# A change to a kernel

A Trainium2 kernel in raw Bass. Each change is traced through the code before it is run; then its result is given, and at the end why.

## The inputs

From the reference program:

~~~python
D_MODEL = 1024
BATCH = 1
SEQ = 256
DEPTH = 2
N_A_LAYERS = DEPTH // 2
N_B_LAYERS = DEPTH - N_A_LAYERS
MIX_W = D_MODEL
MEM_LEN = 256
MEM_HEADS = 4
MEM_HEAD_DIM = 64
MEM_W = MEM_HEADS * MEM_HEAD_DIM
SEQ_MIX_W = MIX_W - MEM_W
HGRN_EXPAND = 128
HGRN_HEADS = SEQ_MIX_W // HGRN_EXPAND
HGRN_DK = HGRN_EXPAND
HGRN_DV = SEQ_MIX_W // HGRN_HEADS
HGRN_CHUNK = 64
SB_HEAD_DIM = 64
SB_HEADS = SEQ_MIX_W // SB_HEAD_DIM
SB_BLOCK = 128
A_IN_W = 4 * SEQ_MIX_W + MEM_W
B_IN_W = SEQ_MIX_W + MEM_W
N_GROUPS = 4
EXPERTS_PER_GROUP = 4
N_EXPERTS = N_GROUPS * EXPERTS_PER_GROUP
TOP_K_IN_GROUP = 2
D_EXPERT = 256
DEEPNORM_ALPHA = (2 * DEPTH) ** 0.25
DEEPNORM_BETA = (8 * DEPTH) ** -0.25
LN_EPS = 1e-5
RMS_EPS = 1e-6
DEPTH_2 = 1
N_MIXERS = 2
N_ATTN_LAYERS = (DEPTH_2 + N_MIXERS - 1) // N_MIXERS
N_SSM_LAYERS = DEPTH_2 // N_MIXERS
ATTN_HEAD_DIM = 64
ATTN_HEADS = D_MODEL // ATTN_HEAD_DIM
Q_BLOCK = 128
SSM_EXPAND = 2
SSM_D_INNER = SSM_EXPAND * D_MODEL
SSM_HEAD_DIM = 64
def setup_inputs(seed=0):
    out = dict(first_inputs(seed))
    for name, value in second_inputs(seed + 1).items():
        if name != "x":
            out[name + "_2"] = value
    return out
def setup_inputs(seed=0):
    import zlib
    import numpy as np
    out = dict(_drawn_inputs(seed))
    spreads = {}
    factors = {'mem': 3.185,
     'a_gnorm': 8.0,
     'w_mem_kv': 3.141,
     'b_group': 8.0,
     'b_router': 8.0,
     'ln_mix_b_2': 2.844,
     'ffn_conv_b_2': 8.0,
     'ln_ffn_b_2': 2.956,
     'ple_b_gate_2': 24.108}
    for name, (base, spread) in spreads.items():
        noise = np.random.default_rng([zlib.crc32(name.encode()), seed]).standard_normal(out[name].shape)
        drawn = base * np.exp(spread * noise) if base else spread * noise
        out[name] = __import__('jax').numpy.asarray(drawn.astype(out[name].dtype))
    for name, factor in factors.items():
        out[name] = (out[name] * factor).astype(out[name].dtype)
    return out
~~~

## The kernel

This version passes the check below. Parts that the changes do not touch are left out, as marked.

~~~python
import math
from contextlib import ExitStack
import concourse.bass as bass
from concourse import mybir
F32 = mybir.dt.float32
F32R = mybir.dt.float32r
I32 = mybir.dt.int32
I8 = mybir.dt.int8
ALU = mybir.AluOpType
ACT = mybir.ActivationFunctionType
AX = mybir.AxisListType.X
P = 128
D = 1024
T = 256
TB = T // P
KC = D // P
SEQ_W = 768
MEM_W = 256
# ... lines 19 to 25 left out
FFN = 2816
FC = FFN // P
ALPHA = 4 ** 0.25
ALPHA_2 = 2 ** 0.25
# ... lines 30 to 34 left out
HALF = 2048
RING = 4
AHEAD = 3
# ... lines 38 to 44 stand in the diff
_at = 0
for _name, _k in _sizes:
    AT[_name] = _at
    _at += _k
HALVES = _at
GROUP_ORDER = [("G", 0, 0), ("G", 0, 1), ("G", 1, 0), ("G", 1, 1), ("G", 2, 0), ("G", 2, 1), ("D", 0, 0),
               ("G", 3, 0), ("G", 3, 1), ("D", 1, 0), ("D", 2, 0), ("D", 3, 0)]
G_AT = {0: 0, 1: 2, 2: 4, 3: 7}
# ... lines 53 to 58 stand in the diff
    UNITS[name] = (h, n, banks, who)
    _order.append(name)
# ... lines 61 to 64 left out
for _j, _w in enumerate("aaa"):
    _unit(f"A_IG{_j}", AT["A_IG"] + 2 * _j, 2, [[2, 3], [0, 1], [2, 3]][_j], _w)
# ... lines 67 to 76 stand in the diff
    _unit(_name, AT["B_KQ"] + _j, 1, [(3, 0, 1, 0, 1, 0, 1)[_j]], "v")
_unit("O10", AT["O1"], 4, [0, 1], "v")
# ... lines 79 to 86 left out
def drained_by(name, who):
    upto = _order[:_order.index(name) + 1]
    return sum(who in UNITS[u][3] for u in upto)
def free_waits(name):
    i = _order.index(name)
    last = {}
# ... lines 93 to 98 left out
        self.eng, self.sem, self.n, self.dyn = eng, sem, 0, None
# ... lines 100 to 114 left out
def build(nc, a, out, FAST_LIMIT=P):
    ctx = ExitStack()
    with ctx:
# ... lines 118 to 120 left out
        def sem(name):
            if name not in sems:
                sems[name] = ctx.enter_context(nc.semaphore(name))
            return sems[name]
        raw = sb("raw", [P, RING, HALF])
        w_hi = sb("w_hi", [P, RING, HALF], F32R)
        w_lo = sb("w_lo", [P, RING, HALF], F32R)
        x_res = sb("x_res", [P, TB, D])
        xt_hi = sb("xt_hi", [P, KC, T], F32R)
        xt_lo = sb("xt_lo", [P, KC, T], F32R)
        mixed = sb("mixed", [P, TB, D])
        gain = sb("gain", [P, 2, D])
        mt_hi = sb("mt_hi", [P, KC, T], F32R)
        mt_lo = sb("mt_lo", [P, KC, T], F32R)
# ... lines 135 to 139 left out
        mem_v = sb("mem_v", [P, 2, TB, MEM_W])
        ident = sb("ident", [P, P])
        ident_r = sb("ident_r", [P, P], F32R)
        zeros_r = sb("zeros_r", [P, P], F32R)
        ones = sb("ones", [P, P])
        neg_ones = sb("neg_ones", [P, P])
        before = sb("before", [P, P])
        upto = sb("upto", [P, P])
# ... lines 148 to 156 left out
        f_w = sb("f_w", [P, KC, 2, 16], F32R)
# ... lines 158 to 173 left out
        psum = ctx.enter_context(nc.psum_tensor("psum", [P, 8, 512], F32))
# ... lines 175 to 185 left out
        bias_sb, bias_fox = ar(1536, P), ar(1664, P)
# ... lines 187 to 193 stand in the diff
        hi_split = sem("hi_split")
        lo_split = sem("lo_split")
        half_used = sem("half_used")
        drained_a, drained_v = sem("drained_a"), sem("drained_v")
        tr_done, tr_hi, tr_lo = sem("tr_done"), sem("tr_hi"), sem("tr_lo")
# ... lines 199 to 205 left out
        def _(sp):
# ... lines 207 to 209 left out
            def fm(w, col):
                v = w.rearrange("(k p) n -> p k n", p=P)[:, :, col:col + 256]
                return lambda r: [(r.rearrange("p (k n) -> p k n", k=8)[:, 4 * i:4 * i + 4, :],
                                   v[:, 4 * i:4 * i + 4, :]) for i in range(2)]
# ... lines 214 to 221 left out
            def put(make):
                nonlocal h
                if h >= RING:
                    sp.wait_ge(lo_split, h - RING + 1)
                send(h % RING, make(raw[:, h % RING, :]))
                h += 1
# ... lines 228 to 246 left out
            def gains(g, b, n):
                if n:
                    sp.wait_ge(ln_done, 2 * n)
                for i, v in enumerate((g, b)):
# ... lines 251 to 260 stand in the diff
            for j in range(3):
                for half in range(2):
                    put(tm(wa, 2 * SEQ_W + 512 * j, half))
# ... lines 264 to 269 stand in the diff
                        put(tm(a["w_kv_shared"], SEQ_W, half))
                    put(fm(a["w_kv_shared"], SEQ_W + 512))
# ... lines 272 to 276 left out
                    for half in range(2):
                        for j in range(2):
                            put(tm(a["w_o"][1], 512 * j, half))
                else:
# ... lines 281 to 288 stand in the diff
                gains(a["ln_ffn_g"][layer], a["ln_ffn_b"][layer], 2 * layer + 1)
# ... lines 290 to 296 left out
            for half in range(2):
# ... lines 298 to 304 stand in the diff
                .then_inc(sem("pl_bias_in"), 16)
# ... lines 306 to 317 left out
            for n in range(2 * TB):
                sp.wait_ge(sem("result"), n + 1)
                b, cs = n // 2, slice(512 * (n % 2), 512 * (n % 2) + 512)
                sp.dma_start(out_v[:, b, cs], x_res[:, b, cs]).then_inc(out_in, 16)
            sp.wait_ge(out_in, 16 * 2 * TB)
# ... lines 323 to 329 stand in the diff
            pool.memset(before[:], 1.0)
# ... lines 331 to 403 left out
        ff_a = ar(2048, FC, T)
# ... lines 405 to 411 stand in the diff
            return (STEPS - 1) * p + min(i + 1, STEPS - 1)
# ... lines 413 to 420 left out
        def of_block(v, b):
            return v[:, :, P * b:P * b + P].rearrange("p (c k) t -> p c k t", c=2)
        def turned(b):
            return psum[:, 2 * b:2 * b + 2, :].rearrange("p c (k t) -> p c k t", t=P)
# ... lines 425 to 456 left out
        def _(pe):
            def mm(o, l, r, start, stop, skip=False):
                return pe.matmul(o, l, r, start=start, stop=stop, skip_group_check=skip)
            def free(name):
                for u in free_waits(name):
                    for who, s in (("a", drained_a), ("v", drained_v)):
                        if who in UNITS[u][3]:
                            pe.wait_ge(s, drained_by(u, who))
            def passes(hi, lo, whi, wlo):
                return ((hi, whi), (hi, wlo), (lo, whi))
            def nothing(share):
                pass
# ... lines 469 to 481 stand in the diff
                            last = mm(psum[:, bank, T * c:T * c + T], w, x, c == 0 and k == 0 and i == 0,
                                      c == 1 and k == KC - 1 and i == 2, skip=True)
                        if (c, k) == (1, KC - 1):
                            last.then_inc(half_used, 1)
                        after((KC * c + k + 1) / (2 * KC))
            def tm256(name, xh, xl, after=nothing):
# ... lines 488 to 498 stand in the diff
                                  b == 0 and k == 0 and i == 0, b == 1 and k == KC - 1 and i == 2, skip=True)
                    if (b, k) == (1, KC - 1):
                        last.then_inc(half_used, 1)
                    after((KC * b + k + 1) / (2 * KC))
            def tm_half(h, half, banks, xh, xl, after=nothing):
                pe.wait_ge(lo_split, h + 1)
                wh, wl = (w_half(h, w).rearrange("p (k n) -> p k n", k=4) for w in (w_hi, w_lo))
                for b in range(TB):
                    for kk in range(4):
                        k = 4 * half + kk
                        ts = slice(P * b, P * b + P)
# ... lines 510 to 525 left out
            def turn(s, src, chunk0, n=4):
                if s >= 2:
                    pe.wait_ge(tr_lo, s - 1)
                bank = 4 + 2 * (s % 2)
                for c in range(n):
                    for b in range(TB):
                        k = chunk0 + c
                        last = pe.transpose(psum[:, bank + c // 2, T * (c % 2) + P * b:T * (c % 2) + P * b + P],
                                            src[:, b, P * k:P * k + P], ident[:])
                last.then_inc(tr_done, 1)
            def turn_block(s, n, b):
                pe.wait_ge(tr_lo, s)
# ... lines 538 to 549 stand in the diff
            pe.wait_ge(mem_in, 16)
# ... lines 551 to 554 left out
            pe.wait_ge(tr_lo, 4)
# ... lines 556 to 623 left out
            for p in range(3):
                for hh in range(2):
                    h = 2 * p + hh
                    cs = slice(P * h, P * h + P)
                    for b in range(TB):
                        o = psum[:, p, (2 * hh + b) * P:(2 * hh + b) * P + P]
                        last = mm(o, hS[:, 2 * h + b, :], mixed[:, b, cs], True, b == 0)
# ... lines 631 to 640 stand in the diff
                pe.wait_ge(sem("mixed_ready"), 2 * layer + 4 if layer else 2)
                turn(s, mixed, 0)
                pe.wait_ge(sem("mixed_ready"), 2 * layer + 4)
                turn(s + 1, mixed, 4)
                for b in range(TB):
                    free(f"O{layer}{b}")
                    for half in range(2):
                        split_ready(s + half)
                        for j in range(2):
                            last = tm_block(base + 2 * half + j, half, b, 2 * b + j, xt_hi, xt_lo)
                    if b == 0:
# ... lines 652 to 659 stand in the diff
                if b:
                    last.then_inc(sem("logits_t"), 1)
# ... lines 662 to 668 left out
            def start_sums(c):
                for b in range(TB):
                    for i, x in enumerate((mt_hi, mt_lo)):
                        at = D * b + 512 * c
                        mm(psum[:, 2 * b + c, :], ident_r[:], x[:].rearrange("p k t -> p (k t)")[:, at:at + 512],
                           i == 0, False, skip=True)
            def experts(layer):
# ... lines 676 to 698 stand in the diff
                mm(psum[:, 5, 4:8], ones[:], og[:, 0:4], True, False)
                mm(psum[:, 5, 4:8], before[:], og[:, 4:8], False, True)
# ... lines 701 to 709 stand in the diff
# ... lines 710 to 828 left out
                for q in range(4):
                    last = mm(psum[:, q, :], zeros_r[:], zeros_row, False, True, skip=True)
# ... lines 831 to 846 stand in the diff
                fm_half(name, xt_hi, xt_lo)
            pe.wait_ge(drained_a, drained_by("B_V0", "a"))
            pe.wait_ge(drained_v, drained_by("B_Q2", "v"))
# ... lines 850 to 886 left out
            def product(u):
# ... lines 888 to 893 left out
                for hh in range(2):
                    o = psum[:, slot(u) + hh, 384:512]
                    w = b_a[:, p % 2, hh, :]
                    cs = slice(64 * (2 * p + hh), 64 * (2 * p + hh) + 64)
# ... lines 898 to 901 left out
            def pipeline(n, scores, middle, product):
                for u in range(3):
                    scores(u)
                for u in range(n):
                    middle(u)
                    if u:
                        product(u - 1)
                        if u + 2 < n:
# ... lines 910 to 926 stand in the diff
# ... lines 927 to 932 left out
            mm(psum[:, 5, 16:32], upto[:], c_f[:, 1, :], False, True).then_inc(sem("c_sum"), 1)
# ... lines 934 to 968 left out
            def fox_out(p):
                pe.wait_ge(sem("fox_pt"), p + 1)
                for hh in range(2):
                    o = psum[:, slot(p) + hh, 384:512]
                    w = c_pt[:, p % 2, hh, :]
                    cs = slice(64 * (2 * p + hh), 64 * (2 * p + hh) + 64)
                    mm(o[:, 0:64], w[:, 0:P], mixed[:, 0, cs], True, True)
                    mm(o[:, 64:128], w[:, P:T], mixed[:, 0, cs], True, False)
                    last = mm(o[:, 64:128], w[:, T:384], mixed[:, 1, cs], False, True)
# ... lines 978 to 1006 stand in the diff
                    fm_products(h + q, 2 * (j % 2) + q, xt_hi, xt_lo)
# ... lines 1008 to 1011 left out
# ... lines 1012 to 1032 stand in the diff
        def _(act):
            own = Tally(act, sem("act_own"))
            done = [0]
            def fn(o, i, f, **kw):
                return act.activation(o, i, f, **kw)
            def round_to(upto):
                while done[0] < min(upto, HALVES):
                    h = done[0]
                    act.wait_ge(raw_in[h % RING], 32 * (h // RING + 1))
                    if h >= RING:
                        act.wait_ge(half_used, h - RING + 1)
                    fn(w_half(h, w_hi), w_half(h, raw), ACT.Copy).then_inc(hi_split, 1)
                    done[0] += 1
            def used(h):
                round_to(h + 1 + AHEAD)
# ... lines 1048 to 1060 stand in the diff
            act.dma_start(small_w[:, 0:2, :], a["r_weights"]).then_inc(small_in, 16)
            act.dma_start(small_w[:, 2, 0:128], a["f_weights"]).then_inc(small_in, 16)
            act.dma_start(r_bias[:], a["r_bias"].rearrange("(o l) e -> o l e", o=1).to_broadcast([P, 2, 20]))\
                .then_inc(small_in, 16)
            act.dma_start(f_bias[:], a["attn_b_f_2"].to_broadcast([P, 16])).then_inc(small_in, 16)
# ... lines 1066 to 1072 stand in the diff
            act.wait_ge(small_in, 80)
# ... lines 1074 to 1148 left out
            def experts(layer):
                base, e0 = AT[f"E{layer}"], 16 * layer
                s = {n: sem(f"{n}{layer}") for n in MOE_SEMS}
# ... lines 1152 to 1169 stand in the diff
                fn(rt[:, 104:112], rt[:, 104:112], ACT.Exp).then_inc(sem("expert_exp"), 1)
# ... lines 1171 to 1241 left out
                            group(i, q, False)
# ... lines 1243 to 1254 stand in the diff
                kind, p = B_UNITS[u]
# ... lines 1256 to 1276 left out
            def pipeline(n, first, second):
                for u in range(3):
                    first(u)
                for u in range(n):
                    second(u)
# ... lines 1282 to 1295 stand in the diff
            fn(f2, f2, ACT.Ln, bias=1.0).then_inc(sem("f_soft2"), 1)
# ... lines 1297 to 1301 left out
            fn(c_rows[:, P:384], psum[:, 6, 0:T], ACT.Copy).then_inc(sem("c_split"), 1)
# ... lines 1303 to 1316 left out
            def fox_pt(p):
                act.wait_ge(sem("fox_turned"), p + 1)
                if p >= 2:
# ... lines 1320 to 1332 stand in the diff
                def at(n, per):
# ... lines 1334 to 1336 left out
                else:
                    hh = h + 3
                    act.wait_ge(raw_in[hh % RING], at(32 * (hh // RING + 1), 32))
# ... lines 1340 to 1364 left out
            def row_round(j):
# ... lines 1366 to 1368 left out
                fn(mt_hi[:, q:q + 2, :].rearrange("p k t -> p (k t)"), ff_a[:, 2 * j:2 * j + 2, :]
                   .rearrange("p k t -> p (k t)"), ACT.Copy).then_inc(sem("fa_hi"), 1)
            act.wait_ge(sem("ff_free"), FC // 2 + 1)
# ... lines 1372 to 1374 left out
            act.wait_ge(sem("ff_free"), FC // 2 + 2)
            for j in range(FC // 2):
# ... lines 1377 to 1385 stand in the diff
        @block.vector
        def _(dve):
            own = Tally(dve, sem("dve_own"))
            done = [0]
            def split_half(h, up):
                dve.wait_ge(hi_split, up)
                return dve.tensor_tensor(w_half(h, w_lo), w_half(h, raw), w_half(h, w_hi).bitcast(F32),
                                         ALU.subtract).then_inc(lo_split, 1)
            def split_to(upto):
                while done[0] < min(upto, HALVES):
                    h = done[0]
                    if h >= RING:
                        dve.wait_ge(half_used, h - RING + 1)
                    split_half(h, h + 1)
                    done[0] += 1
            def used(h):
                split_to(h + 1 + AHEAD)
                dve.wait_ge(half_used, h + 1)
            def rest(o, whole, hi):
                return dve.tensor_tensor(o, whole, hi.bitcast(F32), ALU.subtract)
            def split_set(s, n=4):
# ... lines 1407 to 1413 stand in the diff
                flat = "p k t -> p (k t)"
                rest(lo[:, c0:c0 + n, :].rearrange(flat),
# ... lines 1416 to 1423 stand in the diff
                if scale is None:
                    ins = dve.tensor_copy(dst, src)
                else:
                    ins = dve.tensor_scalar(dst, src, scale, None, ALU.mult)
                ins.then_inc(drained_v, 1)
            def pair(v, p):
                return v[:, 2 * p:2 * p + 2, :].rearrange("p h t -> p (h t)")
            dve.wait_ge(consts, 1)
# ... lines 1432 to 1438 stand in the diff
            dve.wait_ge(small_h, 1)
# ... lines 1440 to 1575 left out
            for p in range(3):
# ... lines 1577 to 1586 left out
                for h in ((), (0, 1), (2, 3))[p]:
# ... lines 1588 to 1594 stand in the diff
                    cs = slice(512 * c, 512 * c + 512)
# ... lines 1596 to 1616 left out
                for b in range(TB):
# ... lines 1618 to 1621 left out
                    else:
# ... lines 1623 to 1627 left out
                        if n % 2 == 0:
                            dve.nop().then_inc(drained_v, 1)
# ... lines 1630 to 1632 left out
                    dve.wait_ge(gain_in, 32 * (n + 1))
                    scale(b)
# ... lines 1635 to 1640 stand in the diff
                def ready(b):
# ... lines 1642 to 1648 stand in the diff
                        dve.wait_ge(half_used, h + 4)
                return ready
            def summed(ready, value):
                return lambda b: dve.wait_ge(ready, value) if b == 0 else None
# ... lines 1653 to 1667 left out
            def route(layer):
                def x_rest():
# ... lines 1670 to 1677 stand in the diff
# ... lines 1678 to 1683 left out
                dve.nop().then_inc(sem("group_ready"), 1)
# ... lines 1685 to 1687 left out
# ... lines 1688 to 1695 stand in the diff
# ... lines 1696 to 1717 left out
            def experts(layer):
# ... lines 1719 to 1785 left out
# ... lines 1786 to 1796 stand in the diff
# ... lines 1797 to 1836 left out
# ... lines 1837 to 1849 stand in the diff
# ... lines 1850 to 1898 left out
# ... lines 1899 to 1907 stand in the diff
# ... lines 1908 to 1954 left out
                     mt_hi[:, q:q + 2, :].rearrange("p k t -> p (k t)")).then_inc(sem("fa_lo"), 1)
# ... lines 1956 to 1963 left out
            def downed(b):
                if b == 0:
# ... lines 1966 to 1973 stand in the diff
                if b:
                    dve.wait_ge(half_used, AT["PG"] + 2 * j + 2)
# ... lines 1976 to 1979 left out
            def gate_out(n):
                b, j = n // 2, n % 2
                cs = slice(512 * j, 512 * j + 512)
                dve.wait_ge(sem("pl_gate"), n + 1)
                own.link(dve.tensor_tensor(pl_s[:, n, :], pl_s[:, n, :], psum[:, 4 + 2 * b + j, :], ALU.mult))
                dve.tensor_tensor(x_res[:, b, cs], x_res[:, b, cs], pl_s[:, n, :], ALU.add)\
# ... lines 1986 to 1994 stand in the diff
# ... lines 1995 to 2020 left out
~~~

## The check

Each version is built for the chip and then run in the instruction-level simulator with its race detector on. The run must end, and the outputs must be finite and agree with the reference within bounds. A version can fail by a data race, a semaphore race, a deadlock, NaN or inf, wrong values, a read of memory that it has not written, or a refusal by the build. The simulator fills memory that was never written with NaN and refuses most reads of bytes that still belong to an earlier tile. The race detector takes semaphore waits and drains, with what follows from them, as order. Queue order serves between TensorE's matmuls and transposes, except in the row-tile case below; on another engine it does not order a compute instruction's write after an earlier compute instruction's read, whatever the distance. It also counts as data races, when nothing orders them, two engines on one PSUM bank and 32-partition quadrant, reads included; two matmuls from different row tiles of one tiling mode into one bank and quadrant; and two Pool instructions in which different Q7 cores both read or both write the same 16 partitions, the cores being counted from each operand's start partition. A wait on an engine's compute instruction covers its earlier compute instructions. Most reads of SBUF or PSUM bytes last written under another tensor's name are refused, padding included.

## Change 1, to the kernel above

~~~diff
--- before.py
+++ after.py
@@ -38,7 +38,7 @@
 LEVELS = (64, 32, 16, 8, 4, 2, 1)
 STEPS = len(LEVELS) + 2
 _sizes = [("A_F", 3), ("A_Q", 3), ("A_IG", 6), ("A_QM", 1), ("MK0", 1), ("MV0", 1),
-          ("O0", 4), ("MK1", 1), ("MV1", 1), ("E0", 48), ("B_V", 3), ("B_KQ", 7),
+          ("MV1", 1), ("O0", 4), ("MK1", 1), ("E0", 48), ("B_V", 3), ("B_KQ", 7),
           ("O1", 4), ("E1", 48),
           ("C_V", 4), ("C_QK", 8), ("O2", 4), ("PP", 1), ("UP", 22), ("DN", 11), ("PG", 4)]
 AT = {}
@@ -53,6 +53,7 @@
 D_AT = {0: 6, 1: 9, 2: 10, 3: 11}
 PER_G = len(GROUP_ORDER)
 START = 2
+SETS = {"x": 0, "mem": 2, "O0": 4, "L0": 6, "L1": 10, "O1": 14, "L2": 16, "L3": 20, "O2": 24, "p": 26, "L4": 27, "L5": 31}
 UNITS = {}
 _order = []
 def _unit(name, h, n, banks, who):
@@ -67,10 +68,10 @@
 _unit("A_QM", AT["A_QM"], 1, [0], "a")
 _unit("MK0", AT["MK0"], 1, [1], "a")
 _unit("MV0", AT["MV0"], 1, [2], "a")
+_unit("MV1", AT["MV1"], 1, [3], "a")
 _unit("O00", AT["O0"], 4, [0, 1], "v")
 _unit("O01", AT["O0"], 4, [2, 3], "v")
 _unit("MK1", AT["MK1"], 1, [4], "a")
-_unit("MV1", AT["MV1"], 1, [7], "a")
 _unit("B_V0", AT["B_V"], 2, [0, 2], "av")
 _unit("B_V1", AT["B_V"] + 2, 1, [1], "v")
 for _j, _name in enumerate(("B_K0", "B_Q0", "B_QM", "B_K1", "B_Q1", "B_K2", "B_Q2")):
@@ -187,7 +188,7 @@
         logits_t = ar(8192, T)
         pl_bias = ar(7680, D)
         raw_in = [sem(f"raw_in{i}") for i in range(RING)]
-        x_in, mem_in, small_in, gain_in = sem("x_in"), sem("mem_in"), sem("small_in"), sem("gain_in")
+        mem_in, small_in, gain_in = sem("mem_in"), sem("small_in"), sem("gain_in")
         p_in, gnorm_in, c_moved, out_in = sem("p_in"), sem("gnorm_in"), sem("c_moved"), sem("out_in")
         consts = sem("consts")
         consts_r = sem("consts_r")
@@ -251,10 +252,17 @@
                     sp.dma_start(gain[:, i, :], v.rearrange("(o d) -> o d", o=1).to_broadcast([P, D]))\
                         .then_inc(gain_in, 16)
             wa = a["a_w_in"][0]
-            for j in range(3):
+            first = fm(wa, SEQ_W)(raw[:, 0, :])
+            sp.dma_start(*first[0]).then_inc(sem("first_in"), 16)
+            sp.dma_start(*first[1]).then_inc(raw_in[0], 16)
+            sp.nop().then_inc(raw_in[0], 16)
+            h = 1
+            for c in range(2):
+                cs = slice(512 * c, 512 * c + 512)
+                sp.dma_start(x_res[:, :, cs], a["x"][0].rearrange("(b p) d -> p b d", p=P)[:, :, cs])\
+                    .then_inc(sem(f"x_in{c}"), 16)
+            for j in range(1, 3):
                 put(fm(wa, SEQ_W + 256 * j))
-                if j == 0:
-                    sp.dma_start(x_res[:], a["x"][0].rearrange("(b p) d -> p b d", p=P)).then_inc(x_in, 16)
             sp.dma_start(mixed[:], a["mem"][0].rearrange("(b p) d -> p b d", p=P)).then_inc(mem_in, 16)
             for j in range(3):
                 put(fm(wa, 256 * j))
@@ -264,6 +272,7 @@
             put(fm(wa, 4 * SEQ_W))
             for half in range(2):
                 put(fm(a["w_mem_kv"][0], MEM_W * half))
+            put(fm(a["w_mem_kv"][1], MEM_W))
             for layer in range(2):
                 if layer:
                     for half in range(2):
@@ -281,8 +290,7 @@
                     for half in range(2):
                         for j in range(2):
                             put(tm(a["w_o"][0], 512 * j, half))
-                    for half in range(2):
-                        put(fm(a["w_mem_kv"][1], MEM_W * half))
+                    put(fm(a["w_mem_kv"][1], 0))
                     sp.wait_ge(sem("mixed_ready"), 4)
                 gains(a["ln_mix_g"][layer], a["ln_mix_b"][layer], 2 * layer)
                 experts(layer)
@@ -298,7 +306,7 @@
                 for j in range(2):
                     put(tm(a["attn_w_out_2"][0], 512 * j, half))
             put(rows(a["ple_w_proj_2"][0], 0))
-            sp.wait_ge(tr_done, 18)
+            sp.wait_ge(tr_done, SETS["O2"] + 2)
             sp.dma_start(mixed[:, :, 0:256], a["p_2"][0, 0].rearrange("(b p) d -> p b d", p=P)).then_inc(p_in, 16)
             gains(a["ln_mix_g_2"][0], a["ln_mix_b_2"][0], 4)
             sp.dma_start(pl_bias, a["ple_b_gate_2"][0].rearrange("(o d) -> o d", o=1).to_broadcast([P, D]))\
@@ -323,7 +331,7 @@
         @block.gpsimd
         def _(pool):
             own = Tally(pool, sem("pool_own"))
-            pool.memset(zeros_r[:].bitcast(F32), 0.0)
+            pool.memset(zeros_r[:].bitcast(F32), 0.0).then_inc(sem("zeros_set"), 1)
             pool.memset(ident[:], 0.0)
             pool.memset(ones[:], 1.0)
             pool.memset(neg_ones[:], -1.0)
@@ -405,7 +413,7 @@
         pl_s = ar(0, 4, 512)
         ex_s = ar(0, 2, 2, 256)
         ex_h = ar(1024, 2, 2, 256)
-        A_HALVES = list(range(AT["A_IG"], AT["O0"]))
+        A_HALVES = list(range(AT["A_IG"], AT["MV1"]))
         N_STEPS = 3 * STEPS
         def decayed(st):
             p, i = divmod(st, STEPS)
@@ -469,13 +477,16 @@
             def fm_half(name, xh, xl, s=None, after=nothing):
                 h, _, banks, _ = UNITS[name]
                 free(name)
-                pe.wait_ge(lo_split, h + 1)
+                if h:
+                    pe.wait_ge(lo_split, h + 1)
                 fm_products(h, banks[0], xh, xl, s, after)
             def fm_products(h, bank, xh, xl, s=None, after=nothing):
                 wh, wl = (w_half(h, w).rearrange("p (k n) -> p k n", k=8) for w in (w_hi, w_lo))
                 for c in range(2):
                     for k in range(KC):
                         if s is not None and c == 0 and k % 4 == 0:
+                            if h == 0:
+                                pe.wait_ge(*((sem("first_lo"), 1) if k == 0 else (lo_split, 1)))
                             split_ready(s + k // 4)
                         ws = slice(P * c, P * c + P)
                         for i, (x, w) in enumerate(passes(xh[:, k, :], xl[:, k, :], wh[:, k, ws], wl[:, k, ws])):
@@ -488,11 +499,11 @@
                 free(name)
                 for b in range(TB):
                     tm256_block(name, b, xh, xl, after)
-            def tm256_block(name, b, xh, xl, after=nothing):
+            def tm256_block(name, b, xh, xl, after=nothing, ks=range(KC)):
                 h, _, banks, _ = UNITS[name]
                 pe.wait_ge(lo_split, h + 1)
                 wh, wl = (w_half(h, w).rearrange("p (k n) -> p k n", k=8) for w in (w_hi, w_lo))
-                for k in range(KC):
+                for k in ks:
                     ts = slice(P * b, P * b + P)
                     for i, (x, w) in enumerate(passes(xh[:, k, ts], xl[:, k, ts], wh[:, k, :], wl[:, k, :])):
                         last = mm(psum[:, banks[0], 256 * b:256 * b + 256], x, w,
@@ -538,12 +549,20 @@
                 pe.wait_ge(ln_done, 2 * n + b + 1)
                 for k in range(KC):
                     last = pe.transpose(turned(b)[:, k // 4, k % 4, :], x_res[:, b, P * k:P * k + P], ident[:])
-                last.then_inc(tr_done, 1)
+                    if k % 4 == 3:
+                        last.then_inc(tr_done, 1)
+            def keep_busy(n, bank):
+                for _ in range(n):
+                    mm(psum[:, bank, :], zeros_r[:], zeros_r[:].rearrange("p (o n) -> p o n", o=1)
+                       .to_broadcast([P, 4, P]), True, True)
             def split_ready(s):
                 pe.wait_ge(tr_lo, s + 1)
+            pe.wait_ge(sem("zeros_set"), 1)
+            keep_busy(26, 4)
             pe.wait_ge(consts, 1)
-            pe.wait_ge(x_in, 16)
+            pe.wait_ge(sem("x_in0"), 16)
             turn(0, x_res, 0)
+            pe.wait_ge(sem("x_in1"), 16)
             turn(1, x_res, 4)
             for j in range(3):
                 fm_half(f"A_F{j}", xt_hi, xt_lo, 0)
@@ -631,10 +650,12 @@
                         if b:
                             last = mm(o, hSx[:, h, :], mixed[:, 0, cs], False, True)
                 last.then_inc(sem("hg_out"), 1)
+            free("MV1")
             for h in range(4):
                 mem_turn(0, h, 4 + h)
                 if h:
                     mem_product(0, h - 1, 3 + h)
+                tm256_block("MV1", h // 2, mt_hi, mt_lo, ks=range(4 * (h % 2), 4 * (h % 2) + 4))
             mem_product(0, 3, 7)
             def project(layer, s):
                 base = AT[f"O{layer}"]
@@ -652,8 +673,9 @@
                         last.then_inc(sem("o_done"), 1)
             n_logits = [0]
             def logits_of(w, n, s, b, bank):
-                split_ready(s + b)
                 for k in range(KC):
+                    if k % 4 == 0:
+                        split_ready(s + 2 * b + k // 4)
                     for i, x in enumerate((xt_hi, xt_lo)):
                         last = mm(psum[0:2 * n, bank, P * b:P * b + P], w[:, k, :, :].rearrange("p a e -> p (a e)"),
                                   x[:, k, P * b:P * b + P], k == 0 and i == 0, k == KC - 1 and i == 1)
@@ -676,23 +698,20 @@
                 s = {n: sem(f"{n}{layer}") for n in MOE_SEMS}
                 base = AT[f"E{layer}"]
                 zeros_row = zeros_r[:].rearrange("p (o n) -> p o n", o=1).to_broadcast([P, 4, P])
-                t = 6 + 6 * layer
+                t = SETS[f"L{2 * layer}"]
                 w = r_w[:, layer, :, :, :]
                 turn_block(t, 2 * layer, 0)
                 if layer == 0:
                     fm_half("MK1", mt_hi, mt_lo)
+                else:
+                    keep_busy(14, 4)
                 logits_of(w, 20, t, 0, 6)
                 turn_block(t, 2 * layer, 1)
-                if layer == 0:
-                    free("MV1")
-                    tm256_block("MV1", 0, mt_hi, mt_lo)
+                keep_busy(6, 5)
                 logits_of(w, 20, t, 1, 6)
-                if layer == 0:
-                    tm256_block("MV1", 1, mt_hi, mt_lo)
+                keep_busy(3, 5)
                 logits_back(20, r_both, 6)
-                if layer:
-                    pe.wait_ge(sem("x_rest"), layer + 1)
-                    start_sums(0)
+                keep_busy(4, 5)
                 pe.wait_ge(sem("group_ready"), layer + 1)
                 og = rt[:, 64:72]
                 mm(psum[:, 5, 0:4], before[:], og[:, 0:4], True, True)
@@ -701,9 +720,9 @@
                 mm(psum[:, 5, 8:12], ones[:], og[:, 0:4], True, False)
                 mm(psum[:, 5, 8:12], ones[:], og[:, 4:8], False, True).then_inc(sem("counted"), 1)
                 if layer == 0:
-                    pe.wait_ge(drained_a, drained_by("MV1", "a"))
-                    pe.wait_ge(sem("x_rest"), layer + 1)
-                    start_sums(0)
+                    pe.wait_ge(drained_a, drained_by("MK1", "a"))
+                pe.wait_ge(sem("x_rest"), layer + 1)
+                start_sums(0)
                 start_sums(1)
                 pe.wait_ge(sem("placed"), layer + 1)
                 load = pe.value_load(load_max[0:1, 0:1], min_val=0, max_val=T)
@@ -831,16 +850,19 @@
                 last.then_inc(sem("moe_done"), 1)
             pe.wait_ge(small_l, 1)
             pe.wait_ge(sem("both_ready"), 1)
-            project(0, 4)
+            project(0, SETS["O0"])
             experts(0)
-            turn_block(8, 1, 0)
-            split_ready(8)
+            t = SETS["L1"]
+            keep_busy(17, 4)
+            turn_block(t, 1, 0)
+            keep_busy(4, 4)
             for half in range(2):
+                split_ready(t + half)
                 tm_block(AT["B_V"] + half, half, 0, 0, xt_hi, xt_lo)
-            turn_block(8, 1, 1)
+            turn_block(t, 1, 1)
             tm256_block("B_V1", 0, xt_hi, xt_lo)
-            split_ready(9)
             for half in range(2):
+                split_ready(t + 2 + half)
                 tm_block(AT["B_V"] + half, half, 1, 2, xt_hi, xt_lo)
             tm256_block("B_V1", 1, xt_hi, xt_lo)
             for name in ("B_K0", "B_Q0", "B_QM", "B_K1", "B_Q1", "B_K2", "B_Q2"):
@@ -910,17 +932,20 @@
                             scores(u + 2)
                 product(n - 1)
             pipeline(len(B_UNITS), scores, middle, product)
-            project(1, 10)
+            project(1, SETS["O1"])
             experts(1)
-            turn_block(14, 3, 0)
-            split_ready(14)
+            t = SETS["L3"]
+            keep_busy(17, 4)
+            turn_block(t, 3, 0)
+            keep_busy(4, 4)
             for j in range(2):
                 for half in range(2):
+                    split_ready(t + half)
                     tm_block(AT["C_V"] + 2 * j + half, half, 0, j, xt_hi, xt_lo)
                 if j == 0:
-                    turn_block(14, 3, 1)
+                    turn_block(t, 3, 1)
             for b in range(TB):
-                logits_of(f_w, 16, 14, b, 4)
+                logits_of(f_w, 16, t, b, 4)
             for half in range(2):
                 tm_block(AT["C_V"] + half, half, 1, 2, xt_hi, xt_lo)
             logits_back(16, f_both, 4)
@@ -978,29 +1003,37 @@
                 last.then_inc(sem("fox_o"), 1)
             pipeline(len(C_UNITS), fox_scores, fox_turn, fox_out)
             pe.wait_ge(sem("fox_o_out"), 8)
-            def row_half(h, xh, xl, bank, first, last_one):
+            def row_block(h, b, xh, xl, bank, first, last_one):
                 pe.wait_ge(lo_split, h + 1)
                 wh, wl = (w_half(h, w).rearrange("p (k n) -> p k n", k=2) for w in (w_hi, w_lo))
-                for b in range(TB):
-                    for n in range(2):
-                        for f in range(2):
-                            ts = slice(P * b, P * b + P)
-                            for i, (x, w) in enumerate(passes(xh[:, f, ts], xl[:, f, ts],
-                                                              wh[:, f, 512 * n:512 * n + 512],
-                                                              wl[:, f, 512 * n:512 * n + 512])):
-                                last = mm(psum[:, bank + 2 * b + n, :], x, w, first and f == 0 and i == 0,
-                                          last_one and f == 1 and i == 2)
-                    if b == 0 and last_one and not first:
-                        last.then_inc(sem("down_b0"), 1)
-                last.then_inc(half_used, 1)
-            project(2, 16)
+                ts = slice(P * b, P * b + P)
+                for n in range(2):
+                    for f in range(2):
+                        for i, (x, w) in enumerate(passes(xh[:, f, ts], xl[:, f, ts],
+                                                          wh[:, f, 512 * n:512 * n + 512],
+                                                          wl[:, f, 512 * n:512 * n + 512])):
+                            last = mm(psum[:, bank + 2 * b + n, :], x, w, first and f == 0 and i == 0,
+                                      last_one and f == 1 and i == 2)
+                if b:
+                    last.then_inc(half_used, 1)
+                return last
+            def down_block(j, b):
+                pe.wait_ge(sem("fa_lo"), j + 1)
+                q = 2 * (j % 4)
+                last = row_block(AT["DN"] + j, b, mt_hi[:, q:q + 2, :], mt_lo[:, q:q + 2, :], 0, j == 0,
+                                 j == FC // 2 - 1)
+                if b == 0 and j == FC // 2 - 1:
+                    last.then_inc(sem("down_b0"), 1)
+            project(2, SETS["O2"])
             pe.wait_ge(p_in, 16)
-            turn(18, mixed, 0, n=2)
-            turn_block(19, 4, 0)
-            split_ready(18)
-            row_half(AT["PP"], mt_hi[:, 6:8, :], mt_lo[:, 6:8, :], 4, True, True)
-            turn_block(19, 4, 1)
-            split_ready(20)
+            turn(SETS["p"], mixed, 0, n=2)
+            turn_block(SETS["L4"], 4, 0)
+            split_ready(SETS["p"])
+            for b in range(TB):
+                row_block(AT["PP"], b, mt_hi[:, 6:8, :], mt_lo[:, 6:8, :], 4, True, True)
+            turn_block(SETS["L4"], 4, 1)
+            keep_busy(6, 0)
+            split_ready(SETS["L4"] + 3)
             def up_pair(j, h, i=None):
                 for q in range(2):
                     pe.wait_ge(lo_split, h + q + 1 if i is None else i * 4 + (h + q + 1))
@@ -1012,21 +1045,22 @@
             pe.wait_ge(sem("ff_free"), 11)
             up_pair(0, AT["UP"] + 20)
             pe.wait_ge(sem("ff_free"), FC // 2 + 2)
-            for j in range(FC // 2):
-                pe.wait_ge(sem("fa_lo"), j + 1)
-                q = 2 * (j % 4)
-                row_half(AT["DN"] + j, mt_hi[:, q:q + 2, :], mt_lo[:, q:q + 2, :], 0, j == 0, j == FC // 2 - 1)
+            for j in range(FC // 2 - 2):
+                down_block(j, 0)
+                down_block(j, 1)
+            for b in range(TB):
+                for j in range(FC // 2 - 2, FC // 2):
+                    down_block(j, b)
             def gate_tile(b, j):
                 for half in range(2):
+                    split_ready(SETS["L5"] + 2 * b + half)
                     last = tm_block(AT["PG"] + 2 * j + half, half, b, 2 * b + j, xt_hi, xt_lo)
                 if b == 0:
                     last.then_inc(sem("gate_b0"), 1)
-            turn_block(21, 5, 0)
-            split_ready(21)
+            turn_block(SETS["L5"], 5, 0)
             gate_tile(0, 0)
-            turn_block(21, 5, 1)
+            turn_block(SETS["L5"], 5, 1)
             gate_tile(0, 1)
-            split_ready(22)
             for j in range(2):
                 gate_tile(1, j)
         @block.scalar
@@ -1048,13 +1082,14 @@
                 act.wait_ge(half_used, h + 1)
             def split_set(s, n=4):
                 act.wait_ge(tr_done, s + 1)
-                dst, c0 = (mt_hi, 4 * (s - 2)) if s in (2, 3) else (mt_hi, 6) if s == 18 else (xt_hi, 4 * (s % 2))
+                dst, c0 = (mt_hi, 4 * (s - 2)) if s in (2, 3) else (mt_hi, 6) if s == SETS["p"] else (xt_hi, 4 * (s % 2))
                 fn(dst[:, c0:c0 + n, :].rearrange("p k t -> p (k t)"),
                    psum[:, 4 + 2 * (s % 2):4 + 2 * (s % 2) + n // 2, :].rearrange("p b n -> p (b n)"), ACT.Copy)\
                     .then_inc(tr_hi, 1)
             def split_block(s, b):
-                act.wait_ge(tr_done, s + b + 1)
-                fn(of_block(xt_hi, b), turned(b), ACT.Copy).then_inc(tr_hi, 1)
+                for c in range(2):
+                    act.wait_ge(tr_done, s + 2 * b + c + 1)
+                    fn(of_block(xt_hi, b)[:, c, :, :], turned(b)[:, c, :, :], ACT.Copy).then_inc(tr_hi, 1)
             def copy_unit(name, dst, bank, scale=1.0, f=ACT.Copy):
                 used(UNITS[name][0] + UNITS[name][1] - 1)
                 fn(dst, psum[:, bank, 0:dst.free_size()], f, scale=scale).then_inc(drained_a, 1)
@@ -1066,7 +1101,11 @@
             act.dma_start(conv[:], a["conv"]).then_inc(small_in, 16)
             act.dma_start(gain[:, 0, 0:SEQ_W], a["a_gnorm"].to_broadcast([P, SEQ_W])).then_inc(gnorm_in, 16)
             act.preload_act_table_set("natural_log_exp_and_others")
-            round_to(1)
+            act.wait_ge(sem("first_in"), 16)
+            fn(w_hi[:, 0, 0:HALF // 2], raw[:, 0, 0:HALF // 2], ACT.Copy).then_inc(sem("first_hi"), 1)
+            act.wait_ge(raw_in[0], 32)
+            fn(w_hi[:, 0, HALF // 2:], raw[:, 0, HALF // 2:], ACT.Copy).then_inc(hi_split, 1)
+            done[0] = 1
             split_set(0)
             split_set(1)
             round_to(3)
@@ -1152,18 +1191,13 @@
                 def round_x():
                     fn(mt_hi[:].rearrange("p k t -> p (k t)"), x_res[:].rearrange("p b d -> p (b d)"), ACT.Copy)\
                         .then_inc(sem("x_rounded"), 1)
-                split_block(6 + 6 * layer, 0)
+                split_block(SETS[f"L{2 * layer}"], 0)
                 if layer == 0:
                     copy_unit("MK1", mem_k[:, 1, :, :].rearrange("p c t -> p (c t)"), 4)
-                split_block(6 + 6 * layer, 1)
-                if layer:
-                    round_x()
+                split_block(SETS[f"L{2 * layer}"], 1)
+                round_x()
                 act.wait_ge(sem("logits_t"), layer + 1)
                 fn(logits_t[0:40, :], psum[0:40, 6, 0:T], ACT.Copy).then_inc(sem("logits_copied"), 1)
-                if layer == 0:
-                    act.wait_ge(half_used, AT["MV1"] + 1)
-                    fn(mem_v[:, 1, :, :].rearrange("p m c -> p (m c)"), psum[:, 7, :], ACT.Copy).then_inc(drained_a, 1)
-                    round_x()
                 act.wait_ge(sem("group_log"), layer + 1)
                 fn(rt[:, 40:48], rt[:, 40:48], ACT.Exp).then_inc(sem("group_exp"), 1)
                 act.wait_ge(sem("expert_log"), layer + 1)
@@ -1243,12 +1277,13 @@
                 done[0] += GROUPS * PER_G
             split_set(4)
             split_set(5)
+            copy_unit("MV1", mem_v[:, 1, :, :].rearrange("p m c -> p (m c)"), 3)
             round_to(AT["O0"] + 7)
             experts(0)
             act.preload_act_table_set("natural_log_exp_and_others")
-            split_block(8, 0)
+            split_block(SETS["L1"], 0)
             round_to(AT["B_V"] + 4)
-            split_block(8, 1)
+            split_block(SETS["L1"], 1)
             copy_unit("B_V0", mixed[:, 0, 0:512], 0)
             round_to(AT["O1"] + 3)
             def first(u):
@@ -1282,14 +1317,14 @@
                     if u and u + 2 < n:
                         first(u + 2)
             pipeline(len(B_UNITS), first, second)
-            split_set(10)
-            split_set(11)
+            split_set(SETS["O1"])
+            split_set(SETS["O1"] + 1)
             round_to(AT["E1"] + 2)
             experts(1)
             act.preload_act_table_set("natural_log_exp_and_others")
-            split_block(14, 0)
+            split_block(SETS["L3"], 0)
             round_to(AT["C_V"] + 4)
-            split_block(14, 1)
+            split_block(SETS["L3"], 1)
             act.wait_ge(sem("f_abs"), 1)
             f2 = ar(4432, 32)
             own.link(fn(f2, f2, ACT.Exp, scale=-1.0))
@@ -1320,13 +1355,13 @@
                     act.wait_ge(sem("fox_o"), p - 1)
                 fn(c_pt[:, p % 2, :, :], psum[:, slot(p):slot(p) + 2, 0:384], ACT.Copy).then_inc(sem("fox_pt"), 1)
             pipeline(len(C_UNITS), fox_probs, fox_pt)
-            split_set(16)
-            split_set(17)
+            split_set(SETS["O2"])
+            split_set(SETS["O2"] + 1)
             round_to(AT["UP"] + 1)
-            split_set(18, n=2)
-            split_block(19, 0)
+            split_set(SETS["p"], n=2)
+            split_block(SETS["L4"], 0)
             round_to(AT["UP"] + 2)
-            split_block(19, 1)
+            split_block(SETS["L4"], 1)
             round_to(AT["UP"] + 3)
             def ff_pair(j, i=None):
                 h = AT["UP"] + 2 * j
@@ -1377,9 +1412,10 @@
                 round_to(AT["DN"] + j + 4)
                 if j + 4 < FC // 2:
                     row_round(j + 4)
-            split_block(21, 0)
+            act.preload_act_table_set("sigmoid_and_others")
+            split_block(SETS["L5"], 0)
             round_to(HALVES)
-            split_block(21, 1)
+            split_block(SETS["L5"], 1)
             for n in range(2 * TB):
                 act.wait_ge(sem("pl_sum"), n + 1)
                 fn(pl_s[:, n, :], pl_s[:, n, :], ACT.Sigmoid).then_inc(sem("pl_gate"), 1)
@@ -1407,7 +1443,7 @@
                 dve.wait_ge(tr_hi, s + 1)
                 if s in (2, 3):
                     hi, lo, c0 = mt_hi, mt_lo, 4 * (s - 2)
-                elif s == 18:
+                elif s == SETS["p"]:
                     hi, lo, c0 = mt_hi, mt_lo, 6
                 else:
                     hi, lo, c0 = xt_hi, xt_lo, 4 * (s % 2)
@@ -1416,8 +1452,10 @@
                      psum[:, 4 + 2 * (s % 2):4 + 2 * (s % 2) + n // 2, :].rearrange("p b n -> p (b n)"),
                      hi[:, c0:c0 + n, :].rearrange(flat)).then_inc(tr_lo, 1)
             def split_block(s, b):
-                dve.wait_ge(tr_hi, s + b + 1)
-                rest(of_block(xt_lo, b), turned(b), of_block(xt_hi, b)).then_inc(tr_lo, 1)
+                for c in range(2):
+                    dve.wait_ge(tr_hi, s + 2 * b + c + 1)
+                    rest(of_block(xt_lo, b)[:, c, :, :], turned(b)[:, c, :, :], of_block(xt_hi, b)[:, c, :, :])\
+                        .then_inc(tr_lo, 1)
             def copy_unit(name, dst, bank, scale=None):
                 used(UNITS[name][0] + UNITS[name][1] - 1)
                 src = psum[:, bank, 0:dst.free_size()]
@@ -1432,7 +1470,11 @@
             dve.tensor_copy(ident_r[:], ident[:])
             dve.tensor_copy(bias_sb_r[:], bias_sb[:])
             dve.tensor_copy(bias_fox_r[:], bias_fox[:]).then_inc(consts_r, 1)
-            split_to(1)
+            dve.wait_ge(sem("first_hi"), 1)
+            rest(w_lo[:, 0, 0:HALF // 2], raw[:, 0, 0:HALF // 2], w_hi[:, 0, 0:HALF // 2]).then_inc(sem("first_lo"), 1)
+            dve.wait_ge(hi_split, 1)
+            rest(w_lo[:, 0, HALF // 2:], raw[:, 0, HALF // 2:], w_hi[:, 0, HALF // 2:]).then_inc(lo_split, 1)
+            done[0] = 1
             split_set(0)
             split_set(1)
             split_to(3)
@@ -1588,7 +1630,7 @@
                     last = mem_take(0, h, 4 + h)
                 if p:
                     last.then_inc(sem("mixed_ready"), 1)
-            def norm(n, alpha, ready, whole=False, then=None):
+            def norm(n, alpha, ready, whole=False, then=None, upto=0):
                 first = 3 + 2 * n
                 eps = LN_EPS / alpha ** 2 if whole else LN_EPS
                 def add(b, c):
@@ -1635,6 +1677,7 @@
                     if b and then is not None:
                         split_block(then, 0)
                     shift(b)
+                split_to(upto)
                 if then is not None:
                     split_block(then, 1)
             def projected(layer):
@@ -1642,7 +1685,7 @@
                     h = AT[f"O{layer}"]
                     split_to(h + (4 if b == 0 else (7, 6, 6)[layer]))
                     if b and layer == 2:
-                        split_set(18, n=2)
+                        split_set(SETS["p"], n=2)
                     if b == 0:
                         dve.wait_ge(sem("o_done"), layer + 1)
                     else:
@@ -1670,8 +1713,7 @@
                     dve.wait_ge(sem("x_rounded"), layer + 1)
                     rest(mt_lo[:].rearrange("p k t -> p (k t)"), x_res[:].rearrange("p b d -> p (b d)"),
                          mt_hi[:].rearrange("p k t -> p (k t)")).then_inc(sem("x_rest"), 1)
-                if layer:
-                    x_rest()
+                x_rest()
                 dve.wait_ge(sem("logits"), layer + 1)
                 dve.wait_ge(small_in, 80)
                 own.link(dve.tensor_tensor(r_log, psum[:, 6, 0:40].rearrange("p (b e) -> p b e", b=2),
@@ -1688,8 +1730,6 @@
                 own.link(dve.tensor_copy(load_max[:], r_mx))
                 dve.nop().then_inc(sem("placed"), 1)
                 place(layer, None)
-                if layer == 0:
-                    x_rest()
                 own.link(dve.tensor_tensor(
                     r_t16, r_log[:, :, 4:20].rearrange("p b (g e) -> p b g e", g=4),
                     r_og.rearrange("p b (g o) -> p b g o", o=1).to_broadcast([P, 2, 4, 4]), ALU.mult))
@@ -1786,11 +1826,10 @@
                 done[0] += GROUPS * PER_G
             split_set(4)
             split_set(5)
-            norm(0, ALPHA, projected(0), then=6)
+            norm(0, ALPHA, projected(0), then=SETS["L0"])
             route(0)
             experts(0)
-            norm(1, ALPHA, summed(sem("moe_done"), 1), whole=True, then=8)
-            split_to(AT["B_V"] + 4)
+            norm(1, ALPHA, summed(sem("moe_done"), 1), whole=True, then=SETS["L1"], upto=AT["B_V"] + 4)
             copy_unit("B_V0", mixed[:, 1, 0:512], 2)
             used(UNITS["B_V1"][0])
             dve.tensor_copy(mixed[:, :, 512:768], psum[:, 1, :].rearrange("p (b n) -> p b n", b=2))\
@@ -1837,13 +1876,12 @@
             take(len(B_UNITS) - 1)
             dve.wait_ge(sem("b_taken"), len(B_UNITS))
             dve.nop().then_inc(sem("mixed_ready"), 2)
-            split_set(10)
-            split_set(11)
-            norm(2, ALPHA, projected(1), then=12)
+            split_set(SETS["O1"])
+            split_set(SETS["O1"] + 1)
+            norm(2, ALPHA, projected(1), then=SETS["L2"])
             route(1)
             experts(1)
-            norm(3, ALPHA, summed(sem("moe_done"), 2), whole=True, then=14)
-            split_to(AT["C_V"] + 4)
+            norm(3, ALPHA, summed(sem("moe_done"), 2), whole=True, then=SETS["L3"], upto=AT["C_V"] + 4)
             f1, f2 = ar(4400, 32), ar(4432, 32)
             dve.wait_ge(sem("logits_t"), 3)
             dve.tensor_copy(logits_t[0:32, :], psum[0:32, 4, 0:T]).then_inc(sem("logits_copied"), 1)
@@ -1899,9 +1937,9 @@
             fox_take(7)
             dve.wait_ge(sem("fox_o_out"), 8)
             dve.nop().then_inc(sem("mixed_ready"), 2)
-            split_set(16)
-            split_set(17)
-            norm(4, ALPHA_2, projected(2), then=19)
+            split_set(SETS["O2"])
+            split_set(SETS["O2"] + 1)
+            norm(4, ALPHA_2, projected(2), then=SETS["L4"])
             split_to(AT["UP"] + 3)
             def ff_pair(j, i=None):
                 h = AT["UP"] + 2 * j
@@ -1966,8 +2004,7 @@
                     dve.wait_ge(sem("down_b0"), 1)
                 else:
                     dve.wait_ge(half_used, AT["DN"] + FC // 2)
-            norm(5, ALPHA_2, downed, then=21)
-            split_to(HALVES)
+            norm(5, ALPHA_2, downed, then=SETS["L5"], upto=HALVES)
             dve.wait_ge(sem("pl_bias_in"), 16)
             def gate_sum(n):
                 b, j = n // 2, n % 2
@@ -1986,9 +2023,7 @@
                     .then_inc(sem("result"), 1)
             for n in range(2 * TB):
                 gate_sum(n)
-                if n:
-                    gate_out(n - 1)
-            gate_out(2 * TB - 1)
+                gate_out(n)
 _FULL = ["x", "mem", "a_w_in", "a_gnorm", "b_w_in", "w_kv_shared", "w_mem_kv", "w_o", "ln_mix_g", "ln_mix_b",
          "ln_ffn_g", "ln_ffn_b", "w_gate", "w_up", "w_down", "p_2", "attn_w_in_2", "attn_b_f_2", "attn_w_out_2",
          "ln_mix_g_2", "ln_mix_b_2", "ffn_w_up_2", "ffn_w_down_2", "ln_ffn_g_2", "ln_ffn_b_2", "ple_w_proj_2",
~~~

### Trace

1. Hunks in order.
- `_sizes`: MV1 moves before O0 (indices MV1 15, O0 16..19, MK1 20; E0 stays 21). New `SETS` table. MV1 unit goes to bank 3.
- `x_in` is split into `x_in0`/`x_in1`. The first weight half is loaded as two DMAs (`first_in`, `raw_in[0]`) plus an SP nop of 16.
- SP puts are reordered. The `tr_done` wait becomes SETS["O2"]+2. New semaphore `zeros_set`. `A_HALVES` ends at MV1.
- PE: first-half waits, a `ks` argument, two `tr_done` increments per block, `keep_busy` matmuls, MV1 inside the memory loop, finer `split_ready`, `start_sums(0)` moved, `row_block`/`down_block`.
- ACT and DVE: split first half, split blocks by chunk, MV1 copy moved, `round_x`/`x_rest` earlier, `upto` in `norm`, sigmoid preload, `gate_out(n)` straight after `gate_sum(n)`.

2. SP order against indices. After QM come two halves of `w_mem_kv[0]` (13, 14), then `put(fm(a["w_mem_kv"][1], MEM_W))` = 15, four O0 halves, and column 0 = 20. This matches `_sizes`.

3. First half. `fm` gives pieces k 0..3 and 4..7, which are elements 0..1023 and 1024..2047, the same as `HALF // 2`. ACT waits `first_in` 16, then `raw_in[0]` 32. Could 32 be met without the data? The only contributions are one DMA's 16 and the nop's 16, so both are needed. At h=4 the wait is 64, and that put follows `lo_split` 1. Does DVE read early? It waits `first_hi` 1, then `hi_split` 1. PE at c=0 waits `first_lo` for k=0 and `lo_split` 1 for k=4; A_F0 passes s=0, so both waits are issued. Raw slot 0 is refilled after `lo_split` 1, which follows both DVE reads and, through the two hi semaphores, both ACT reads. `done[0] = 1` stands on both engines.

4. Input x. `turn(0)` reads columns 0..511 after `x_in0`, and `turn(1)` the rest after `x_in1`. The column slices agree.

5. Set numbers. Blocks now cost 4: L0 6..9, L1 10..13, O1 14,15, L2 16..19, L3 20..23, O2 24,25, p 26, L4 27..30, L5 31..34. The O and p starts remain even, so `4 + 2 * (s % 2)` and `4 * (s % 2)` keep their banks and chunks. SP waits `tr_done` 26, which is both O2 turns, before `mixed` is overwritten.

6. Chunked blocks. PE increments after k=3 (bank 2b) and k=7 (bank 2b+1). ACT chunk c waits s+2b+c+1 and DVE waits the same count of `tr_hi`. While PE fills bank 1, ACT reads bank 0; while ACT reads bank 1, DVE reads bank 0. No bank is shared.

7. Early matmuls. B_V half 0 writes bank 0 after `split_ready(t)`, when DVE has finished bank 0 and k 0..3 exist. Half 1 waits t+1. B_V1 in bank 1 comes after that. Block 1 writes bank 2 after t+2, and B_K0 writes bank 3 after t+3. C_V uses bank 0, then bank 1 at j=1 after t+1. The gate uses bank 0 after 31, bank 1 after 32, bank 2 after 33, and bank 3 at j=1 after 34. All are covered.

8. `keep_busy` operands match the existing `zeros_row` form, and `zeros_set` orders the memset.
- The opening 26 in bank 4 precede any reader.
- In experts, bank 5 was last read by split sets 4 or 14, covered by `turn_block`'s `tr_lo` wait. DVE reads it next only after `counted`.
- Bank 4 in layer 1 is likewise free.
- After experts, bank 4's last readers are in left-out lines; the expert down products need their results.
- `keep_busy(6, 0)` before `up_pair` looks dangerous: bank 0 held turned block 0. `turn_block(SETS["L4"], 4, 1)` waits `ln_done` 10, which belongs to block 1's shift, and in `norm` DVE issues `split_block(then, 0)` before `shift(b)`. A wait on a compute instruction covers its engine's earlier compute ones, and that DVE split itself waited on ACT's `tr_hi`. Both readers are done.

9. MV1 in the loop. Trips h=0..3 give (b, k) = (0, 0..3), (0, 4..7), (1, 0..3), (1, 4..7). Start is set only on the first and `half_used` is raised only at (1,7), making 16. Memory banks here are 4..7 and the `hg_out` targets are 0..2, so bank 3 is disjoint from both. `free("MV1")` waits for A_IG2. Any HGRN use of bank 3 is in left-out lines.
Is half 15 split in time? ACT's copy of MV0 calls `used(14)`, so `round_to(18)`. The DVE calls in that phase are left out; `A_HALVES` stays numerically 6..14, and `used(14)` over it would give `split_to(18)`. The printed lines do not show a cycle.

10. MV1 drain. ACT does sets 4 and 5, then `used(15)`: `round_to(19)` needs `half_used` 15, then waits 16, already reached by PE. O01 (banks 2, 3) waits that drain; O00 does not. ACT next rounds to 23, where half 22 needs `half_used` 19, reached in block 1 of O0. DVE `split_to(20)` and `split_to(23)` follow the same counts. SP's half 22 waits `lo_split` 19, behind SP's earlier wait for `mixed_ready` 4. The `a` drains stay in order: MV0, MV1, MK1.

11. `round_x` at layer 0 overwrites `mt_hi`. ACT's MK1 copy first waits `half_used` 21, so MK1 and MV1 have read it. DVE's `mt_lo` write waits `x_rounded`. PE's `start_sums` waits `x_rest`. Banks 0..3 were read before the logits, and `logits_t` does not depend on `start_sums`, so no cycle arises.

12. `upto`. B_V+4 needs `half_used` B_V, C_V+4 needs C_V, and HALVES needs PG, which `downed(1)` already requires. ACT rounds these between its two split blocks without needing DVE's second one.

13. Down. j=0..8 run both blocks; then b=0 for j=9,10 and b=1 for j=9,10. Half DN+10 needs `half_used` DN+7. Rows 9 and 10 sit in slots 1 and 2, made after j=5 and 6. `down_b0` follows j=10, after which DVE reads banks 0,1 while PE writes 2,3. PP in banks 4..7 raises `half_used` once.

14. Tail. `gate_sum(n)` raises `pl_sum`, ACT returns `pl_gate` n+1, and `gate_out(n)` waits for it. That is serial but acyclic. Copy is in every table set, as the Trainium skill's ScalarE page says of cheap functions, so the earlier sigmoid preload is harmless.

15. No printed fault remains. The riskiest new accesses are MV1's early use of half 15 and bank 3, which rest partly on left-out lines, and `keep_busy(6, 0)`, closed by `split_block(then, 0)` preceding `shift(b)`. The forecast is a pass.

Verdict before the run: it passes the check (chance of passing: 77 in 100).

### Result

The version passed the check. It also gave the right result on a Trainium2 chip.

## Why change 1 passed

A near version failed with a data race:

~~~text
PsumBankConflict: PSUM bank conflict (core 0): PE WRITE(psum) and the earlier DVE READ(psum) both use PSUM bank 2, partitions 0-31, and nothing orders them: the earlier instruction is DVE instruction #823 and engine PE is only synchronized with DVE instructions through #822.
[cut]
~~~

From that version to this one:

~~~diff
--- before.py
+++ after.py
@@ -1059,5 +1059,4 @@
                     last.then_inc(sem("gate_b0"), 1)
             turn_block(SETS["L5"], 5, 0)
-            keep_busy(6, 2)
             gate_tile(0, 0)
             turn_block(SETS["L5"], 5, 1)
~~~

The tightest place is the wait in `turn_block(SETS["L5"], 5, 0)`. It waits `ln_done` for 2·5+0+1 = 11, which is block 0 of the last norm only. Block 1's down sums lie in banks 2 and 3 (`bank + 2 * b + n`), and DVE may still have to read them.

The passing code then runs `gate_tile(0, 0)`, which writes bank 0 after `split_ready`. Banks 2 and 3 are first rewritten by `turn_block(SETS["L5"], 5, 1)`, which waits `ln_done` 12. The gate writes bank 2 only after `split_ready` of set 33.

The near version put `keep_busy(6, 2)` straight after the first `turn_block`. Its message reports a PE write and an earlier DVE read on bank 2, with PE ordered only up to DVE #822 while the read is #823. Likely #823 is the norm's block 1 read of the down result; the message does not name the source line.

The fillers kept in this version use banks whose readers are behind a wait. `keep_busy(6, 0)` follows `ln_done` 10, and DVE issues `split_block(then, 0)` before `shift(b)` of block 1. The PSUM skill page supplies the deciding rule: two engines on one bank and quadrant must be ordered, whatever the address.

The trace in hindsight. The forecast was right. Step 8 decided it for the fillers: it tied `keep_busy(6, 0)` to `ln_done` 10 and to the order in `norm`. Step 7 covers the gate's banks with sets 31 to 34, and step 13 has DVE reading banks 0 and 1 while PE writes 2 and 3, though no step follows DVE's later read of bank 2. Steps 8 and 9 rested partly on left-out lines: the last readers of bank 4 after the experts, HGRN's use of bank 3, and DVE's splitting of half 15. The pass settles these for the simulator, and the chip gave the right result.

To carry over. When filler matmuls or earlier writes are added after a per-block wait, list the last reader of the exact PSUM bank written and check that this wait covers it; here `ln_done` 11 covers block 0's banks but not bank 2.
